# A change to a kernel

A Trainium2 kernel in raw Bass. Each change is traced through the code before it is run; then its result is given, and at the end why.

## The inputs

From the reference program:

~~~python
D_MODEL = 1024
BATCH = 1
SEQ = 512
DEPTH = 1
CONV_WIDTH = D_MODEL
CONV_KERNEL = 31
N_RET_HEADS = 8
RET_QK_DIM = D_MODEL // N_RET_HEADS
RET_V_DIM = 2 * RET_QK_DIM
RET_QK_WIDTH = N_RET_HEADS * RET_QK_DIM
RET_V_WIDTH = N_RET_HEADS * RET_V_DIM
RET_CHUNK = 128
ROPE_BASE = 10000.0
D_FF = 2816
FFN_CONV_KERNEL = 3
LN_EPS = 1e-5
DEEPNORM_ALPHA = (2.0 * DEPTH) ** 0.25
DEEPNORM_BETA = (8.0 * DEPTH) ** -0.25
N_MOD = 6
IN_SIZES = (RET_QK_WIDTH, RET_QK_WIDTH, RET_V_WIDTH, RET_V_WIDTH,
            CONV_WIDTH, CONV_WIDTH, D_MODEL, D_MODEL)
IN_WIDTH = sum(IN_SIZES)
IN_SPLITS = tuple(int(s) for s in np.cumsum(IN_SIZES)[:-1])
_first_inputs = first_inputs
_narrow_inputs = first_inputs
GRID_W = 64
CTX_LEN = 256
D_MIX = D_MODEL
HG_WIDTH = D_MIX // 2
HG_HEAD_DIM = 128
HG_HEADS = HG_WIDTH // HG_HEAD_DIM
ML_WIDTH = D_MIX - HG_WIDTH
ML_HEADS = 4
ML_V_DIM = ML_WIDTH // ML_HEADS
ML_QK_DIM = ML_V_DIM // 2
ML_QK_WIDTH = ML_HEADS * ML_QK_DIM
CONV_K = 3
def setup_inputs(seed=0):
    out = dict(first_inputs(seed))
    for name, value in second_inputs(seed + 1).items():
        if name != "x":
            out[name + "_2"] = value
    for name, value in third_inputs(seed + 2).items():
        if name != "x":
            out[name + "_3"] = value
    return out
def setup_inputs(seed=0):
    import zlib
    import numpy as np
    out = dict(_drawn_inputs(seed))
    spreads = {}
    factors = {'norm1_w_2': 3.003,
     'ml_conv_w_2': 7.916,
     'ml_conv_b_2': 115.197,
     'ml_norm_w_2': 5.507,
     'meta_tokens_3': 4.549,
     'attn_norm_g_3': 8.0,
     'mla_q_norm_g_3': 8.0,
     'w_uq_3': 3.714,
     'mla_kv_norm_g_3': 8.0,
     'ffn_norm_g_3': 8.0,
     'final_norm_g_3': 27.053}
    for name, (base, spread) in spreads.items():
        noise = np.random.default_rng([zlib.crc32(name.encode()), seed]).standard_normal(out[name].shape)
        drawn = base * np.exp(spread * noise) if base else spread * noise
        out[name] = jnp.asarray(drawn.astype(out[name].dtype))
    for name, factor in factors.items():
        out[name] = (out[name] * factor).astype(out[name].dtype)
    return out
~~~

## The kernel

This version passes the check below. Parts that the changes do not touch are left out, as marked.

~~~python
from contextlib import ExitStack
import numpy as np
import concourse.bass as bass
from concourse import mybir
F32 = mybir.dt.float32
F32R = mybir.dt.float32r
U8 = mybir.dt.uint8
I32 = mybir.dt.int32
ALU = mybir.AluOpType
ACT = mybir.ActivationFunctionType
AX = mybir.AxisListType
P = 128
D = 1024
DT = D // P
SEQ, CTX, META = 512, 256, 16
TOK = CTX + SEQ
LAT = CTX
FF = 2816
FT = FF // P
# ... lines 20 to 39 left out
RAW, PARTED = 3, 2
A_X = 0
A_XC = A_X + DT * SEQ
# ... lines 43 to 45 left out
A_S = A_LOW + PARTED * PIECE
ARENA = A_S + 32288
class Signal:
    def __init__(self, handle):
        self.sem, self.base = handle, 0
# ... lines 51 to 54 left out
class Arena:
    def __init__(self, below, above):
        self.below, self.above = below, above
# ... lines 58 to 62 left out
class Core:
    def __init__(self, nc, ctx, ap):
        self.nc, self.ap = nc, ap
        def sb(name, shape, dt=F32):
            return ctx.enter_context(nc.sbuf_tensor(name, shape, dt))
        def sig(name):
            self.signals.append(Signal(ctx.enter_context(nc.semaphore(name))))
            return self.signals[-1]
# ... lines 71 to 73 left out
        self.arena = Arena(sb("streams", [P, A_S]), sb("arena", [P, ARENA - A_S]))
# ... lines 75 to 77 left out
        self.vec = sb("vec", [P, NVEC])
        self.mod1 = sb("mod1", [P, 48])
        self.mod2 = sb("mod2", [P, 72, 2])
# ... lines 81 to 86 stand in the diff
        self.tri = sb("tri", [P, 2, P])
        self.rot32, self.rot96 = self.tri[:, 0, :], self.tri[:, 1, :]
        self.neg = sb("neg", [P, P])
        self.strip = sb("strip", [P, 4, P])
        self.sq = sb("sq", [P, 3, 512])
        self.rstd = sb("rstd", [P, 512])
        self.middle = self.rstd[:, 384:512]
# ... lines 94 to 99 stand in the diff
        self.X = self.a(A_X, DT, SEQ)
        self.XC = self.a(A_XC, DT, CTX)
        self.loaded = sig("loaded")
# ... lines 103 to 111 left out
        self.low_made = sig("low_made")
        self.piece_done = sig("piece_done")
        self.mod_done = sig("mod_done")
        self.bank_free = [sig(f"bank_free{b}") for b in range(8)]
        self.act_done = sig("act_done")
        self.dve_done = sig("dve_done")
        self.pe_done = sig("pe_done")
        self.parted = sig("parted")
        self.averaged = sig("averaged")
# ... lines 121 to 126 stand in the diff
        self.more = [sig(f"more{i}") for i in range(16)]
        self.bank_uses = [0] * 8
        self.bank_turn, self.bank_set = 0, range(8)
        self.pieces = []
# ... lines 131 to 136 left out
    def v(self, name, j=0, n=1):
        at = VEC_AT[name]
        return self.vec[:, at + j:at + j + n]
    def a(self, at, a, b):
        return self.arena[:, at:at + a * b].rearrange("p (a b) -> p a b", b=b)
    def as_terms(self, at, size):
        if (at, size) not in self.rounded:
            self.rounded[at, size] = self.nc.alloc_sbuf_tensor_at(f"terms_{at}_{size}", [P, size], F32R,
                                                                  offset=self.offset + 4 * at)
        return self.rounded[at, size]
    def r(self, at, a, b):
        return self.as_terms(at, a * b)[:, :].rearrange("p (a b) -> p a b", b=b)
    def take_bank(self):
        b = self.bank_set[self.bank_turn % len(self.bank_set)]
        self.bank_turn += 1
        self.bank_uses[b] += 1
        return b, self.bank_uses[b] - 1
# ... lines 154 to 156 left out
    def high(self, m):
        at = m % PARTED * PIECE
        return self.highs[:, at:at + self.pieces[self.dense_at[m]][1]]
    def low(self, m):
        at = m % PARTED * PIECE
        return self.lows[:, at:at + self.pieces[self.dense_at[m]][1]]
# ... lines 163 to 181 left out
    def make_high(self, act, m):
        if m >= len(self.dense_at):
            return
        n = self.dense_at[m]
        self.raw_there(act, n)
        if m >= PARTED:
            act.wait_ge(self.piece_done.sem, m - PARTED + 1)
        act.activation(self.high(m), self.raw(n), ACT.Copy).then_inc(self.high_made.sem, 1)
# ... lines 190 to 204 left out
    k.plan = {}
# ... lines 206 to 210 left out
    def dense(name, key=None, cuts=None, cols=P, tiles=None, mods=()):
        w = ap[name]
        tiles = tiles or range(w.shape[0])
        cuts = cuts or [(0, w.shape[2] // cols)]
        total, at = len(tiles) * len(cuts), 0
# ... lines 216 to 228 left out
        k.plan[key or name] = made
# ... lines 230 to 233 left out
    whole = [(0, 8), (8, 16), (16, 22)]
# ... lines 235 to 266 left out
    pieces, dense, counts = (), (), {}
    def sync(self, sp):
        pass
    def tensor(self, pe):
        pass
# ... lines 272 to 280 left out
class Modulation:
    def __init__(self, k, vector, out, junk):
        self.k, self.vector_of, self.out, self.junk = k, vector, out, junk
# ... lines 284 to 294 left out
    def before(self, dve, m):
        for q in self.k.rows_before[m] if m < len(self.k.rows_before) else ():
# ... lines 297 to 304 stand in the diff
        self.first, self.lead, self.last = first, None, None
        self.steps = len(self.tiles) // per
# ... lines 307 to 309 left out
        self.banks = [[k.take_bank() for _ in chunks] for _ in self.tiles]
# ... lines 311 to 317 left out
    def bank(self, n, c=0):
        a, b = self.chunks[c]
        return self.k.bank[self.banks[n][c][0]][:, :b - a]
    def free(self, n, c=0):
        return self.k.bank_free[self.banks[n][c][0]].sem, 1
    def evicted(self, eng, n, c=0):
        b, uses = self.banks[n][c]
        eng.wait_ge(self.k.bank_free[b].sem, uses + 1)
# ... lines 326 to 339 left out
    def tensor(self, pe):
        for i in range(self.steps):
            self.tensor_step(pe, i)
    def sweeps(self, pe):
        k, cols, norm, c = self.k, self.cols, self.paired, len(self.chunks) - 1
        pair = [(n, *self.tiles[n][0]) for n in range(2)]
        for n, m, _, _ in pair:
# ... lines 347 to 349 left out
        for n, m, _, kts in pair if c else ():
# ... lines 351 to 355 left out
        for n, m, _, kts in pair:
            pe.wait_ge(k.low_made.sem, m + 1)
            high, low = k.high(m), k.low(m)
# ... lines 359 to 364 left out
        for n, m, _, kts in pair:
# ... lines 366 to 370 left out
            mm.then_inc(k.piece_done.sem, 1)
    def three(self, pe, n, c, kk, kts):
        k, cols = self.k, self.cols
        m, _, _ = self.tiles[n][0]
        at, out = slice(kk * cols, (kk + 1) * cols), self.bank(n, c)
        x_high, x_low = self.src(kk, c)
        pe.matmul(out, k.high(m)[:, at], x_high, start=kk == 0, stop=False)
        pe.matmul(out, k.high(m)[:, at], x_low, start=False, stop=False)
        return pe.matmul(out, k.low(m)[:, at], x_high, start=False, stop=kk == kts - 1)
    def tensor_step(self, pe, i):
        k, cols = self.k, self.cols
# ... lines 382 to 388 stand in the diff
                    pe.wait_ge(k.bank_free[b].sem, uses)
            start, kts = self.tiles[n][0][1], self.tiles[n][-1][2]
            for m, a, b in self.tiles[n]:
                pe.wait_ge(k.low_made.sem, m + 1)
                high, low = k.high(m), k.low(m)
                for c in range(len(self.chunks)):
                    out = self.bank(n, c)
                    for kk in range(a, b):
                        if n == 0 and c == 0 and self.ready:
                            self.ready(pe, kk - start)
                        at = slice((kk - a) * cols, (kk - a + 1) * cols)
                        x_high, x_low = self.src(kk - start, c)
                        pe.matmul(out, high[:, at], x_high, start=kk == start, stop=False)
                        pe.matmul(out, high[:, at], x_low, start=False, stop=False)
                        mm = pe.matmul(out, low[:, at], x_high, start=False, stop=kk == kts - 1)
                mm.then_inc(k.piece_done.sem, 1)
    def some(self, pe, n, c, a, b, told=None):
        k, cols = self.k, self.cols
        m, _, kts = self.tiles[n][0]
        bank, uses = self.banks[n][c]
        if a == 0:
            if uses:
                pe.wait_ge(k.bank_free[bank].sem, uses)
            pe.wait_ge(k.low_made.sem, m + 1)
        high, low, out = k.high(m), k.low(m), self.bank(n, c)
        for kk in range(a, b):
            at = slice(kk * cols, (kk + 1) * cols)
            x_high, x_low = self.src(kk, c)
# ... lines 417 to 419 left out
        if b == kts:
            if c == len(self.chunks) - 1:
                mm.then_inc(k.piece_done.sem, 1)
# ... lines 423 to 427 left out
    def scalar_step(self, act, i):
        if self.lead:
            self.lead(act, i, self)
        for n in range(self.per * i, self.per * (i + 1)):
# ... lines 432 to 437 stand in the diff
    def vector(self, dve):
# ... lines 439 to 451 left out
class TokenDense(Dense):
    def __init__(self, k, name, src, rows, act, row=None, **rest):
        super().__init__(k, name, src, [(0, 512)] * len(rows), 1, act, **rest)
        self.rows, self.row = rows, row
    def bank(self, n, t=0):
        return self.k.bank[self.banks[n][t][0]][:self.rows[t], :]
    def tensor_step(self, pe, i):
        k = self.k
        for b, uses in self.banks[i]:
# ... lines 461 to 479 left out
def run(k, passes):
# ... lines 481 to 508 left out
    for p in in_turn():
# ... lines 510 to 516 stand in the diff
            squared = lambda j: early[j % len(early)]
        self.squared, self.slots = squared or (lambda j: k.sq[:, j % 3, :n]), nt if squared else 3
        self.gain, self.post, self.shift, self.parts, self.after = gain, post, shift, parts, after
# ... lines 520 to 523 left out
        self.sum_bank = k.take_bank()
        self.shifts = bool(post or shift)
# ... lines 526 to 537 stand in the diff
        w = self.strip
        for g in range(4):
# ... lines 540 to 542 left out
    def widen(self, pe, of, x):
        w = self.strip
        for g in range(4):
# ... lines 546 to 551 stand in the diff
        self.sums(pe)
        self.widened(pe)
    def bank_there(self, pe, of):
        if of[1]:
            pe.wait_ge(self.k.bank_free[of[0]].sem, of[1])
    def means_of(self, pe):
        k, nt = self.k, self.nt
# ... lines 559 to 568 left out
    def sums(self, pe):
        k, nt = self.k, self.nt
        self.bank_there(pe, self.sum_bank)
        for j in range(nt):
            if self.early:
                pe.wait_ge(*k.squared_early(j + 1))
            else:
                pe.wait_ge(*k.act_done(j + 1))
            self.by_strips(pe, self.sum_bank, self.squared(j), j == 0, j == nt - 1).then_inc(k.pe_done.sem, 1)
    def widened(self, pe):
        k = self.k
        pe.wait_ge(*k.inverted(1))
        self.widen(pe, self.sum_bank, k.rstd[:, :self.strip]).then_inc(k.widened.sem, 1)
    def scalar(self, act):
        if self.center:
# ... lines 584 to 589 stand in the diff
        act.wait_ge(*k.pe_done(1))
        if k.spread.base:
# ... lines 592 to 594 left out
    def early_square(self, act, j):
        k = self.k
        self.after(act, j)
        if j >= len(self.early):
            act.wait_ge(*k.pe_done(j - len(self.early) + 1))
        act.activation(self.squared(j), self.src(j), ACT.Square).then_inc(k.squared_early.sem, 1)
    def squares(self, act):
# ... lines 602 to 620 left out
    def shifted(self, act):
# ... lines 622 to 624 left out
        for j in range(self.nt):
            act.wait_ge(*k.dve_done(self.centred + 1 + j))
            bias = self.shift(j) if self.shift else 0.0
# ... lines 628 to 631 left out
            if self.parts:
                if self.post:
                    act.wait_ge(*k.act_done(done))
# ... lines 635 to 640 stand in the diff
        dve.wait_ge(*k.act_done((0 if self.early else self.nt) + self.act_each * (j + 1)))
        if self.shift and not self.post:
            ins = dve.scalar_tensor_tensor(low, self.whole(j), self.shift(j), high, ALU.add, ALU.subtract)
        else:
            ins = dve.tensor_tensor(low, self.whole(j), high, ALU.subtract)
        ins.then_inc(k.parted.sem, 1)
    def centring(self, dve):
        k = self.k
        dve.wait_ge(*k.spread(1))
        for j in range(self.nt):
            dve.tensor_tensor(self.whole(j), self.src(j), self.bank(self.mean_bank), ALU.subtract
                              ).then_inc(k.dve_done.sem, 1)
        dve.wait_ge(*k.dve_done(self.nt))
        dve.sem_inc(k.bank_free[self.mean_bank[0]].sem, 1)
    def inverse(self, dve):
        k, w = self.k, self.strip
        dve.wait_ge(*k.rooted(1))
        dve.reciprocal(k.rstd[:, :w], k.rstd[:, :w]).then_inc(k.inverted.sem, 1)
# ... lines 659 to 665 stand in the diff
                ins = dve.scalar_tensor_tensor(self.whole(j), x, self.gain(j), rstd, ALU.mult, ALU.mult)
            else:
                ins = dve.tensor_tensor(self.whole(j), x, rstd, ALU.mult)
# ... lines 669 to 676 stand in the diff
    def vector(self, dve):
        if self.center:
# ... lines 679 to 681 left out
    def high_ready(self, eng, j):
        eng.wait_ge(*self.k.act_done(self.act_each * (j + 1 - self.nt)))
    def ready(self, eng, j):
        if self.parts:
            eng.wait_ge(*self.k.parted(j + 1 - self.nt))
        elif self.shifts:
# ... lines 688 to 693 stand in the diff
        self.squares_at = k.a(A_XC, heads, 512)
        self.banks = [k.take_bank() for _ in range(heads)]
        n = heads
        self.counts = {k.act_done: n, k.pe_done: n, k.rooted: n, k.inverted: n, k.widened: n, k.dve_done: 2 * n}
    def sums(self, pe):
        k = self.k
        for h, (b, uses) in enumerate(self.banks):
            if uses:
                pe.wait_ge(k.bank_free[b].sem, uses)
            pe.wait_ge(*k.act_done(h + 1))
            for g in range(4):
                mm = pe.matmul(k.bank[b][32 * g:32 * g + 32, :P], k.mean[:, 2, 0:32],
                               self.squares_at[:, h, g * P:(g + 1) * P], start=True, stop=True)
            mm.then_inc(k.pe_done.sem, 1)
    def widened(self, pe):
        k = self.k
        for h, (b, _) in enumerate(self.banks):
            pe.wait_ge(*k.inverted(h + 1))
            for g in range(4):
                mm = pe.matmul(k.bank[b][:, g * P:(g + 1) * P], k.strip[:, g, :], k.rstd[:, h * P:(h + 1) * P],
                               start=True, stop=True)
            mm.then_inc(k.widened.sem, 1)
    def squares(self, act):
# ... lines 717 to 722 left out
        for h, (b, _) in enumerate(self.banks):
# ... lines 724 to 740 left out
        for h, (b, _) in enumerate(self.banks):
# ... lines 742 to 745 left out
        for h, (b, _) in enumerate(self.banks):
            dve.wait_ge(*k.dve_done(self.heads + h + 1))
            dve.sem_inc(k.bank_free[b].sem, 1)
    def tensor(self, pe):
        self.sums(pe)
        self.widened(pe)
# ... lines 752 to 761 left out
    def __init__(self, k, src, parts, nt, after=None):
        self.k, self.src, self.parts, self.nt, self.after = k, src, parts, nt, after
        self.counts = {k.act_done: nt, k.parted: nt}
# ... lines 765 to 778 left out
        self.k, self.dense, self.norm, self.at = k, dense, norm, at
        self.counts = {s: dense.counts.get(s, 0) + norm.counts.get(s, 0) for s in (*dense.counts, *norm.counts)}
# ... lines 781 to 803 left out
    def tensor(self, pe):
        self.woven(pe, self.steps_of["pe"], self.dense.tensor_step)
# ... lines 806 to 827 left out
LAT_ONLY = [(0, SEQ)]
class Start(Pass):
    def __init__(self, k):
        self.k = k
        self.counts = {k.loaded: 16 * 8, k.x_loaded: 32, k.c_loaded: 16, k.c_made: 1, k.constants: 9}
# ... lines 833 to 839 left out
        tiles = slice(n * half, n * half + n)
# ... lines 841 to 875 left out
    def __init__(self, k, whole, gain, shift, parts):
        super().__init__(k, lambda j: k.X[:, j, :], whole, DT, SEQ, 0, LN_EPS, True, gain, None, shift, parts)
        self.counts[k.gained] = 2
    def sync(self, sp):
        self.k.fetch_to(sp, self.k.dense_at[PARTED - 1])
    def tensor(self, pe):
        pe.wait_ge(*self.k.x_loaded(0))
        pe.wait_ge(*self.k.constants(0))
        super().tensor(pe)
# ... lines 885 to 920 left out
    def __init__(self, k):
        self.k, self.taken = k, 0
# ... lines 923 to 960 left out
def to_tiles(k, name, src, chunks, func, dst, bias=None, ready=None, beside=None, paired=None):
# ... lines 962 to 966 left out
    return Dense(k, name, src, chunks, 1, act_evict, ready=ready, beside=beside, paired=paired)
class RowParts(Pass):
    def __init__(self, k):
        self.k, self.counts = k, {k.act_done: 1, k.constants: 3}
# ... lines 971 to 994 left out
    sums = value_sums(k)
# ... lines 996 to 1006 left out
    def __init__(self, k, done):
        self.k, self.done, self.counts = k, done, {k.loaded: 16}
# ... lines 1009 to 1073 left out
        self.counts = {self.swapped: n, self.folded: 4 * n, self.roped: 2 * n, self.scored: 4 * n,
                       self.weighted: 4 * n, self.summed: n, self.squared: 2 * n, self.copied: n, self.varied: n,
                       self.rooted: n, self.inverted: n, self.widened: n, self.normed: n, self.tabled: 16 * n}
        self.qk = k.a(B1_QK, 16, 512)
        self.decay = k.a(B1_DECAY, 2, 512)
        self.at = [0, 512, 896, 1152]
# ... lines 1080 to 1083 left out
        at = self.at[j]
# ... lines 1085 to 1088 left out
        bank, col = self.where[j]
# ... lines 1090 to 1213 left out
    def __init__(self, k, retention):
        self.k, self.retention, self.counts = k, retention, {k.c_loaded: 32, k.c_made: 2}
# ... lines 1216 to 1228 left out
    def __init__(self, k, down):
        self.k, self.down, self.counts = k, down, {k.c_loaded: 16, k.c_made: 1}
# ... lines 1231 to 1242 left out
    def __init__(self, k):
        self.k, self.counts = k, {k.gained: 2}
# ... lines 1245 to 1252 left out
    r, low, high = k.a(B1_QK, 16, 512), k.r(B1_QK, 16, 512), k.r(B1_V, 16, 512)
# ... lines 1254 to 1257 left out
    def lows(dve, i):
        dve.wait_ge(*k.act_done(i + 1))
        dve.tensor_tensor(low[:, i, :], r[:, i, :], high[:, i, :], ALU.subtract).then_inc(k.parted.sem, 1)
# ... lines 1261 to 1277 left out
def retention_out(k):
    gate = k.a(B1_GB, DT, 512)
    r_high, r_low = k.r(B1_V, 16, 512), k.r(B1_QK, 16, 512)
    high, low = k.r(B1_HIGH, DT, 512), k.r(B1_LOW, DT, 512)
    def act_evict(act, i, d):
        act.wait_ge(*k.dve_done(i + 1))
        act.activation(high[:, i, :], k.X[:, i, :], ACT.Copy).then_inc(k.act_done.sem, 1)
    def lows(dve, i):
        dve.wait_ge(*k.act_done(i + 1))
        dve.tensor_tensor(low[:, i, :], k.X[:, i, :], high[:, i, :], ALU.subtract).then_inc(k.parted.sem, 1)
    def dve_evict(dve, i, d):
# ... lines 1289 to 1298 left out
def residual(k, name, src, chunks, gate, alpha=1.0, ready=None, reloaded=False, x=None, squares=None):
# ... lines 1300 to 1302 left out
    def act_evict(act, i, d):
        if i == 0:
            if reloaded:
                act.wait_ge(*k.x_loaded(0))
# ... lines 1307 to 1330 stand in the diff
    return made
def behind(k, dense_squares, norm):
    dense_squares.append(norm)
    return norm
# ... lines 1335 to 1340 stand in the diff
    def scalar(self, act):
        k = self.k
        act.wait_ge(*k.parted(0))
        act.dma_start(k.X, k.ap["x_t"].rearrange("(k p) t -> p k t", p=P)).then_inc(k.x_loaded.sem, 16)
def conv_up(k, src, parts, norm):
    y = k.stage
    def lows(dve, i):
        dve.wait_ge(*k.act_done(4 * i + 4))
        dve.tensor_tensor(parts(i)[1], y[:, i % 2, 0, :512], parts(i)[0], ALU.subtract).then_inc(k.parted.sem, 1)
    def act_evict(act, i, d):
        if i >= 2:
            act.wait_ge(*k.parted(i - 1))
        for g in range(2):
            d.done(act, 2 * i + g)
            act.activation(y[:, i % 2, g, :512], d.bank(2 * i + g), ACT.Identity, bias=k.v("ffn_b", 2 * i + g),
                           scale=k.v("ffn_w", 6 * i + 3 * g + 2)).then_inc(k.act_done.sem, 1)
# ... lines 1357 to 1360 left out
    def dve_evict(dve, i, d):
# ... lines 1362 to 1366 left out
        for g in range(2):
            dve.wait_ge(*k.dve_done(3 * i + g + 1))
            out = y[:, i % 2, g, 2:512]
            dve.scalar_tensor_tensor(out, d.bank(2 * i + g)[:, :510], k.v("ffn_w", 6 * i + 3 * g), out,
                                     ALU.mult, ALU.add).then_inc(*d.free(2 * i + g))
# ... lines 1372 to 1375 left out
        dve.tensor_tensor(y[:, i % 2, 0, :512], y[:, i % 2, 0, :512], y[:, i % 2, 1, :512], ALU.mult
                          ).then_inc(k.dve_done.sem, 1)
        if i == FT - 1:
# ... lines 1379 to 1385 stand in the diff
    def whole(i):
        return k.stage[:, i % 2, :, :].rearrange("p a b -> p (a b)")
    def lows(dve, i):
        dve.wait_ge(*k.act_done(i + 1))
        dve.tensor_tensor(parts(i)[1], whole(i)[:, :total], parts(i)[0], ALU.subtract).then_inc(k.parted.sem, 1)
# ... lines 1391 to 1396 stand in the diff
        for c in range(nch):
# ... lines 1398 to 1403 stand in the diff
            d.evicted(dve, 2 * i, c)
            dve.tensor_tensor(s, s, d.bank(2 * i + 1, c), ALU.mult).then_inc(*d.free(2 * i + 1, c))
        if i:
# ... lines 1407 to 1413 stand in the diff
    def sync(self, sp):
# ... lines 1415 to 1417 left out
def terms(k, high_at, low_at, n, width):
    high, low = k.r(high_at, n, width), k.r(low_at, n, width)
    return lambda j: (high[:, j, :], low[:, j, :])
def block_one(k):
# ... lines 1422 to 1435 left out
    whole = k.a(B1_V, DT, SEQ)
# ... lines 1437 to 1476 left out
    centred = k.a(B1_HIDDEN, DT, SEQ)
    second = Norm(k, lambda j: k.X[:, j, :], lambda j: centred[:, j, :], DT, SEQ, 0, LN_EPS, True,
                  lambda j: k.gain[:, 1, j:j + 1], None, lambda j: k.mod1[:, 24 + j:25 + j], h, ln1.ready)
    hidden = terms(k, B1_HIDDEN, B1_HIDDEN + FT * SEQ, FT, SEQ)
    up = conv_up(k, h_src, hidden, second)
# ... lines 1482 to 1509 left out
ML_RUN = A_XC
# ... lines 1511 to 1520 left out
LAST_HIDDEN = A_S + 8192
BOTH = [(0, CTX), (CTX, TOK)]
class SecondGains(Pass):
    def __init__(self, k, rows, a, b, gains, gates):
        self.k, self.rows, self.a, self.b, self.gains, self.gates = k, rows, a, b, gains, gates
        self.counts = {k.gained: 2}
# ... lines 1527 to 1532 left out
        for at, w in self.gains:
            ins = dve.scalar_tensor_tensor(k.gain[:, at, :], k.mod2[:, 24 * (at // 2) + 8:24 * (at // 2) + 16, w], 1.0,
                                           k.v(f"norm{at // 2 + 1}", 0, 8), ALU.add, ALU.mult)
        for at, t, w in self.gates:
# ... lines 1537 to 1560 left out
    gated, ready, scored, merged, turned, turn_copied, kv_done, states, summed, taken, placed = k.more[0:11]
# ... lines 1562 to 1582 left out
    def bank(n, lev):
        return B[(8 * n + lev) % 3]
# ... lines 1585 to 1773 left out
        self.tiles = [(d, i) for d in (self.of_keys, self.of_queries, self.of_gates) for i in range(d.steps)]
# ... lines 1775 to 1780 left out
    def low(self, gp, n):
        d, i = self.tiles[n]
        d.gpsimd_step(gp, i)
# ... lines 1784 to 1792 left out
        at = ML_QX + 512 * t if t < 2 else ML_X + 512 * (t - 2)
# ... lines 1794 to 1809 left out
    def there(self, eng):
        for t in range(2):
            for c in range(2):
                self.of_keys.evicted(eng, t, c)
# ... lines 1814 to 1842 left out
        at = ML_DIAG + P * (9 * t + tap)
# ... lines 1844 to 1851 left out
        bank, uses = self.banks[t]
# ... lines 1853 to 1861 left out
        bank, _ = self.banks[t]
# ... lines 1863 to 1867 left out
    def __init__(self, k, gates, heads, chain, inputs):
        self.k, self.gates, self.heads, self.chain, self.inputs = k, gates, heads, chain, inputs
        self.counts = dict(heads.counts)
        self.counts.update({chain.smoothed: 3, chain.folded: 2, chain.scanned: 10, k.loaded: 16,
                            inputs.tapped: 24, inputs.weights_made: 2, inputs.queries_in: 2})
        inputs.banks = [k.take_bank() for _ in range(2)]
# ... lines 1874 to 1880 left out
    def tensor(self, pe):
        self.heads.sums(pe)
        self.gates.tensor(pe)
        self.heads.widened(pe)
        for t in range(2):
            self.inputs.smoothed(pe, t)
# ... lines 1887 to 1911 left out
    sums = k.arena[:, ML_RUN:ML_RUN + 2 * TOK].rearrange("p (d t) -> p d t", t=TOK)
# ... lines 1913 to 1915 left out
    def __init__(self, k):
        self.k = k
        self.raw, self.sums, self.top = gate_rows(k)
        self.soft = k.a(ML_SOFT, 2, TOK)
        self.ones = k.arena[:, ML_ONES:ML_ONES + TOK]
        self.smoothed, self.folded, self.scanned = k.more[0:3]
# ... lines 1922 to 1934 left out
        act.activation(soft, soft, ACT.Exp, scale=-1.0).then_inc(self.smoothed.sem, 1)
        act.wait_ge(*self.smoothed(2))
        act.activation(soft, soft, ACT.Ln, bias=1.0).then_inc(self.smoothed.sem, 1)
# ... lines 1938 to 1951 left out
        ones, sums, top, scanned = self.ones, self.sums, self.top, self.scanned
# ... lines 1953 to 1985 left out
    spread, negated, clipped, weighed, scored, probed, summed, saved, bounded, inverted, widened, finished, placed = \
# ... lines 1987 to 2181 left out
    meta, whole = k.a(A_XC, DT, META), k.a(A_XC + 256, DT, META)
    high, low = k.r(B3_HIGH, DT, META + SEQ), k.r(B3_LOW, DT, META + SEQ)
# ... lines 2184 to 2187 left out
    def __init__(self, k):
        self.k, self.counts = k, {k.loaded: 16, k.c_loaded: 64}
# ... lines 2190 to 2203 left out
def block_two(k, before, down_one):
    parts = [(k.r(at, DT, n), k.r(at + DT * n, DT, n)) for at, n in ((B2_CTX, CTX), (B2_LAT, SEQ))]
# ... lines 2206 to 2214 left out
    def modulated(m, at, c, after, whole, early=None):
        n = SEQ if c else CTX
        whole = k.a(whole, DT, n)
# ... lines 2218 to 2249 left out
    passes.append(to_tiles(k, "w_f2", src, BOTH, ACT.Copy, lambda i, c: fpre[:, i, slice(*BOTH[c])],
                           ready=lambda pe, kk: pe.wait_ge(*k.parted(kk + 1 - DT))))
# ... lines 2252 to 2263 left out
    hidden = terms(k, LAST_HIDDEN, LAST_HIDDEN + FT * SEQ, FT, SEQ)
    first = Halves(k, lambda j: outs[j], h, HEADS2)
    heads = HeadNorms(k, k.a(ML_OUT, HEADS2, 512), "ml_norm", k.a(ML_O, HEADS2, 512), HEADS2)
    halves = Halves(k, lambda j: outs[HEADS2 + j], lambda j: h(HEADS2 + j), HEADS2, heads.ready)
# ... lines 2268 to 2277 stand in the diff
    slots = [k.arena[:, A_XC + 512 * j:A_XC + 512 * (j + 1)] for j in (1, 2, 3)] + [k.sq[:, j, :] for j in (1, 2, 0)]
    slots += [k.arena[:, at:at + 512] for at in (ARENA - 1040, ARENA - 528)]
# ... lines 2280 to 2289 left out
KEYS = [(0, META)] + [(a, a + P) for a in QUERY]
# ... lines 2291 to 2345 left out
    def bias(self, b):
        at = A3_BIAS + BIAS_AT[b]
        return self.k.arena[:, at:at + WIDTH[b]]
# ... lines 2349 to 2432 left out
        def there(tile, c=0):
            dense, i = self.tiles[tile]
            return lambda eng, j: dense.evicted(eng, i + j, c)
# ... lines 2436 to 2745 left out
    def __init__(self, k):
        self.k, self.counts = k, {k.loaded: 32}
# ... lines 2748 to 2751 left out
    def tensor(self, pe):
        pe.wait_ge(*self.k.loaded(32))
class Over(Pass):
    def __init__(self, mixing):
        self.mixing = mixing
    def tensor(self, pe):
        self.mixing.over(pe)
def block_three(k, before):
# ... lines 2760 to 2780 left out
    def pair(h):
# ... lines 2782 to 2797 left out
    normed = k.a(LAST_HIDDEN, DT, SEQ)
    hidden = terms(k, LAST_HIDDEN, LAST_HIDDEN + FT * SEQ, FT, SEQ)
# ... lines 2800 to 2809 stand in the diff
    return [halves, mixed, middle, up, down, final]
class Store(Pass):
    def __init__(self, k, last, out):
        self.k, self.last, self.out = k, last, out
    def sync(self, sp):
        k = self.k
        rows = self.out.rearrange("(k p) t -> p k t", p=P)
        for j in range(DT):
            self.last.ready(sp, j)
            sp.dma_start(rows[:, j, :], k.X[:, j, :]).then_inc(k.stored.sem, 16)
# ... lines 2820 to 3004 left out
~~~

## The check

Each version is built for the chip and then run in the instruction-level simulator with its race detector on. The run must end, and the outputs must be finite and agree with the reference within bounds. A version can fail by a data race, a semaphore race, a deadlock, NaN or inf, wrong values, a read of memory that it has not written, or a refusal by the build. The simulator fills memory that was never written with NaN and refuses most reads of bytes that still belong to an earlier tile.

## Change 1, to the kernel above

~~~diff
--- before.py
+++ after.py
@@ -81,6 +81,7 @@
         self.gain = sb("gain", [P, 8, DT])
         self.eps = sb("eps", [P, 2])
         self.unused = sb("unused", [P, 1])
+        self.bent = sb("bent", [P, 4])
         self.ident = sb("ident", [P, P])
         self.rot = sb("rot", [P, P])
         self.masks = sb("masks", [P, 16, P], U8)
@@ -94,6 +95,7 @@
         at = nc.sbuf_base
         self.stage = sb("stage", [P, 2, 2, 516])
         self.stage_r = nc.alloc_sbuf_tensor_at("stage_r", [P, 2064], F32R, offset=at)
+        self.shift_r = self.as_terms(ARENA - 1056, 2 * DT)[:, :].rearrange("p (a b) -> p a b", b=2)
         self.row, self.row_r = self.arena.above[:, ARENA - A_S - 2048:], self.as_terms(ARENA - 2048, 2048)
         self.highs, self.lows = self.as_terms(A_HIGH, PARTED * PIECE), self.as_terms(A_LOW, PARTED * PIECE)
         self.bank = [ctx.enter_context(nc.psum_tensor(f"bank{i}", [P, 512], F32)) for i in range(8)]
@@ -121,6 +123,14 @@
         self.spread = sig("spread")
         self.rooted = sig("rooted")
         self.squared_early = sig("squared_early")
+        self.ahead_high = sig("ahead_high")
+        self.ahead_low = sig("ahead_low")
+        self.roots_kept = sig("roots_kept")
+        self.shift_high = sig("shift_high")
+        self.shift_parted = sig("shift_parted")
+        self.shift_summed = sig("shift_summed")
+        self.ahead_gated = sig("ahead_gated")
+        self.ahead_made = sig("ahead_made")
         self.inverted = sig("inverted")
         self.widened = sig("widened")
         self.stored = sig("stored")
@@ -297,8 +307,10 @@
             self.row(dve, q)
 class Dense(Pass):
     def __init__(self, k, name, src, chunks, per=1, act=None, dve=None, counts=None, ready=None, first=None,
-                 beside=None, paired=None):
-        self.beside, self.paired = beside, paired
+                 beside=None, paired=None, ahead=None):
+        self.beside, self.paired, self.ahead = beside, paired, ahead
+        if ahead:
+            ahead.dense = self
         self.k, self.src, self.chunks, self.per = k, src, chunks, per
         self.tiles = k.plan[name]
         self.act_evict, self.dve_evict, self.counts, self.ready = act, dve, counts or {}, ready
@@ -382,7 +394,7 @@
         if self.paired and i == 0:
             self.sweeps(pe)
         for n in range(self.per * i, self.per * (i + 1)):
-            if self.paired and n < 2:
+            if self.paired and n < 2 or self.ahead and n < self.ahead.tiles:
                 continue
             for b, uses in self.banks[n]:
                 if uses:
@@ -432,6 +444,8 @@
             for m, _, _ in self.tiles[n]:
                 if self.last and m == self.tiles[-1][-1][0]:
                     self.last(act)
+                if self.ahead and m + PARTED in self.ahead.after_tile.values():
+                    continue
                 self.k.make_high(act, m + PARTED)
         if self.act_evict:
             self.act_evict(act, i, self)
@@ -510,7 +524,7 @@
         pass
 class Norm(Pass):
     def __init__(self, k, src, whole, nt, n, mean, eps, center, gain=None, post=None, shift=None, parts=None,
-                 after=None, squared=None, early=None):
+                 after=None, squared=None, early=None, ahead=None):
         self.k, self.src, self.whole, self.nt, self.n, self.center = k, src, whole, nt, n, center
         self.early, self.lows_last = early, False
         if early:
@@ -526,12 +540,15 @@
         self.means = 1 if center else 0
         self.centred = nt if center else 0
         self.act_each = (1 if post or not parts else 0) + (1 if parts else 0) if self.shifts or parts else 0
+        self.ahead = ahead
         self.counts = {k.pe_done: self.means + nt, k.act_done: nt + nt * self.act_each,
                        k.dve_done: self.centred + nt, k.parted: nt if parts else 0,
                        k.rooted: 1, k.inverted: 1, k.widened: 1, k.averaged: self.means, k.spread: self.means}
         if early:
             self.counts[k.squared_early] = nt
             self.counts[k.act_done] -= nt
+        if ahead:
+            self.counts.update(ahead.counts)
     def bank(self, of):
         return self.k.bank[of[0]][:, :self.n]
     def by_strips(self, pe, of, x, start, stop):
@@ -546,6 +563,9 @@
             mm = pe.matmul(self.k.bank[of[0]][:, g * w:(g + 1) * w], self.k.strip[:, g, :], x, start=True, stop=True)
         return mm
     def tensor(self, pe):
+        if self.ahead:
+            self.ahead.tensor(pe, self)
+            return
         if self.center:
             self.means_of(pe)
             self.means_widened(pe)
@@ -584,6 +604,8 @@
             self.averages(act)
         self.squares(act)
         self.root(act)
+        if self.ahead:
+            self.ahead.keep_roots(act, self)
         self.shifted(act)
     def averages(self, act):
         k = self.k
@@ -635,6 +657,8 @@
                 act.activation(self.parts(j)[0], self.whole(j), ACT.Identity, bias=0.0 if self.post else bias
                                ).then_inc(k.act_done.sem, 1)
                 done += 1
+            if self.ahead:
+                self.ahead.next_high(act, j)
     def lows(self, dve, j):
         k = self.k
         high, low = self.parts(j)
@@ -659,7 +683,12 @@
     def scaling(self, dve):
         k, nt = self.k, self.nt
         rstd = self.bank(self.sum_bank)
-        dve.wait_ge(*k.widened(1))
+        if self.ahead:
+            rstd = k.rstd[:, :]
+            dve.wait_ge(*k.roots_kept(1))
+            dve.sem_inc(k.bank_free[self.sum_bank[0]].sem, 1)
+        else:
+            dve.wait_ge(*k.widened(1))
         for j in range(nt):
             x = self.whole(j) if self.center else self.src(j)
             if self.gain:
@@ -669,8 +698,9 @@
             ins.then_inc(k.dve_done.sem, 1)
             if self.parts and j >= 1 and not self.lows_last:
                 self.lows(dve, j - 1)
-        dve.wait_ge(*k.dve_done(self.centred + nt))
-        dve.sem_inc(k.bank_free[self.sum_bank[0]].sem, 1)
+        if not self.ahead:
+            dve.wait_ge(*k.dve_done(self.centred + nt))
+            dve.sem_inc(k.bank_free[self.sum_bank[0]].sem, 1)
         if self.parts:
             for j in range(0 if self.lows_last else nt - 1, nt):
                 self.lows(dve, j)
@@ -688,6 +718,98 @@
             eng.wait_ge(*self.k.act_done(j + 1 - self.nt))
         else:
             eng.wait_ge(*self.k.dve_done(j + 1 - self.nt))
+class Ahead:
+    def __init__(self, k, name, x, gain, parts, tiles, shift=None):
+        self.k, self.x, self.gain, self.parts, self.shift = k, x, gain, parts, shift
+        self.tiles, self.dense = tiles, None
+        self.pieces = [t[0][0] for t in k.plan[name][:tiles + PARTED]]
+        self.after_tile = dict(zip((1, 4, 7), self.pieces[PARTED:2 * tiles - 1 if tiles > 2 else 2 * PARTED]))
+        self.counts = {k.ahead_high: DT, k.ahead_low: DT, k.roots_kept: 1}
+        if shift:
+            self.shift_banks = [k.take_bank() for _ in range(tiles // 2)]
+            self.counts.update({k.shift_high: 1, k.shift_parted: 1, k.shift_summed: tiles // 2})
+    def high(self, act, j):
+        act.activation(self.parts(j)[0], self.x(j), ACT.Identity, scale=self.gain(j)).then_inc(self.k.ahead_high.sem, 1)
+    def low(self, dve, j):
+        k = self.k
+        dve.wait_ge(*k.ahead_high(j + 1))
+        high, low = self.parts(j)
+        dve.scalar_tensor_tensor(low, self.x(j), self.gain(j), high, ALU.mult, ALU.subtract).then_inc(k.ahead_low.sem, 1)
+    def shift_highs(self, act):
+        if self.shift:
+            act.activation(self.k.shift_r[:, :, 0], self.shift, ACT.Copy).then_inc(self.k.shift_high.sem, 1)
+    def shift_lows(self, dve):
+        k = self.k
+        if self.shift:
+            dve.wait_ge(*k.shift_high(1))
+            dve.tensor_tensor(k.shift_r[:, :, 1], self.shift, k.shift_r[:, :, 0], ALU.subtract
+                              ).then_inc(k.shift_parted.sem, 1)
+    def some(self, pe, n, a, b):
+        k, d = self.k, self.dense
+        m, c = self.pieces[n], len(d.chunks) - 1
+        high, low, out = k.high(m), k.low(m), d.bank(n, c)
+        if a == 0:
+            bank, uses = d.banks[n][c]
+            if uses:
+                pe.wait_ge(k.bank_free[bank].sem, uses)
+            pe.wait_ge(k.low_made.sem, m + 1)
+        for kk in range(a, b):
+            if n == 0:
+                pe.wait_ge(*k.ahead_low(kk + 1))
+            x_high, x_low = self.parts(kk)
+            at = slice(kk * P, (kk + 1) * P)
+            pe.matmul(out, high[:, at], x_high, start=kk == 0, stop=False)
+            pe.matmul(out, high[:, at], x_low, start=False, stop=False)
+            mm = pe.matmul(out, low[:, at], x_high, start=False, stop=kk == DT - 1)
+        if b < DT:
+            return
+        if self.shift:
+            bank, uses = self.shift_banks[n // 2]
+            if n == 0:
+                pe.wait_ge(*k.shift_parted(1))
+            if n % 2 == 0 and uses:
+                pe.wait_ge(k.bank_free[bank].sem, uses)
+            out = k.bank[bank][:, n % 2 * 2:n % 2 * 2 + 2]
+            for kk in range(DT):
+                at = slice(kk * P, (kk + 1) * P)
+                pe.matmul(out, high[:, at], k.shift_r[:, kk, :], start=kk == 0, stop=False)
+                mm = pe.matmul(out, low[:, at], k.shift_r[:, kk, :], start=False, stop=kk == DT - 1)
+        mm.then_inc(k.piece_done.sem, 1)
+    def tensor(self, pe, norm):
+        self.some(pe, 0, 0, 2)
+        norm.sums(pe)
+        self.some(pe, 0, 2, 5)
+        norm.widened(pe)
+        self.some(pe, 0, 5, DT)
+        for n in range(1, self.tiles):
+            self.some(pe, n, 0, DT)
+    def keep_roots(self, act, norm):
+        k = self.k
+        act.wait_ge(*k.widened(1))
+        act.activation(k.rstd[:, :], norm.bank(norm.sum_bank), ACT.Copy).then_inc(k.roots_kept.sem, 1)
+    def next_high(self, act, j):
+        if j in self.after_tile:
+            self.k.make_high(act, self.after_tile[j])
+    def there(self, eng, n):
+        eng.wait_ge(self.k.piece_done.sem, self.pieces[n] + 1)
+    def scaled(self, dve, n, out):
+        self.there(dve, n)
+        dve.tensor_tensor(out, self.dense.bank(n, len(self.dense.chunks) - 1), self.k.rstd[:, :], ALU.mult
+                          ).then_inc(*self.dense.free(n, len(self.dense.chunks) - 1))
+    def sum_shift(self, dve, pair):
+        k = self.k
+        if self.shift:
+            bank, _ = self.shift_banks[pair]
+            self.there(dve, 2 * pair + 1)
+            dve.tensor_reduce(k.bent[:, 2 * pair:2 * pair + 2], k.bank[bank][:, 0:4].rearrange("p (a b) -> p a b", b=2),
+                              AX.X, ALU.add).then_inc(k.shift_summed.sem, 1)
+            dve.wait_ge(*k.shift_summed(pair + 1))
+            dve.sem_inc(k.bank_free[bank].sem, 1)
+    def bias(self, eng, n):
+        if not self.shift:
+            return 0.0
+        eng.wait_ge(*self.k.shift_summed(n // 2 + 1 - self.tiles // 2))
+        return self.k.bent[:, n:n + 1]
 class HeadNorms(Pass):
     def __init__(self, k, out, weight, gate, heads):
         self.k, self.out, self.weight, self.gate, self.heads = k, out, weight, gate, heads
@@ -1307,24 +1429,38 @@
             for n in range(DT):
                 act.activation(tile(n, 0), tile(n, 0), ACT.Copy, scale=alpha).then_inc(k.act_done.sem, 1)
     def act_square(act, i, d):
+        ahead = squares[0].ahead
         if i:
             squares[0].early_square(act, i - 1)
+            if ahead:
+                ahead.high(act, i - 1)
+        elif ahead:
+            ahead.shift_highs(act)
         if i == DT - 1:
             k.roots_next(act)
     def act_last(act):
         squares[0].early_square(act, DT - 1)
+        if squares[0].ahead:
+            squares[0].ahead.high(act, DT - 1)
     def act_roots(act, i, d):
         if alpha != 1.0:
             act_evict(act, i, d)
         if i == DT - 2 and squares is None:
             k.roots_next(act)
     def dve_evict(dve, i, d):
+        ahead = squares[0].ahead if squares else None
+        if ahead and i:
+            ahead.low(dve, i - 1)
+        elif ahead:
+            ahead.shift_lows(dve)
         d.done(dve, i)
         if alpha != 1.0:
             dve.wait_ge(*k.act_done(i + 1))
         for c in reversed(range(nch)):
             dve.scalar_tensor_tensor(tile(i, c), d.bank(i, c), gate(i, c) if gate else 1.0, tile(i, c),
                                      ALU.mult, ALU.add).then_inc(*d.free(i, c))
+        if ahead and i == DT - 1:
+            ahead.low(dve, i)
     made = Dense(k, name, src, chunks, 1, act_roots, dve_evict, {k.act_done: DT} if alpha != 1.0 else None, ready)
     if squares is not None:
         made.lead, made.last = act_square, act_last
@@ -1335,6 +1471,11 @@
 def staged_slots(k):
     staged = k.stage[:, :, :, :].rearrange("p a b c -> p (a b c)")
     return [staged[:, 512 * j:512 * (j + 1)] for j in range(4)] + [k.sq[:, j, :] for j in (1, 2, 0)]
+def last_hidden(k, gain, name, shift=None):
+    high = k.r(LAST_HIDDEN + (FT - DT) * SEQ, DT, SEQ)
+    low = k.r(LAST_HIDDEN + (2 * FT - DT) * SEQ, DT, SEQ)
+    slots = staged_slots(k) + [k.arena[:, LAST_HIDDEN + DT * SEQ:LAST_HIDDEN + (DT + 1) * SEQ]]
+    return Ahead(k, name, lambda j: k.X[:, j, :], gain, lambda j: (high[:, j, :], low[:, j, :]), 4, shift), slots
 class Reload(Pass):
     def __init__(self, k):
         self.k, self.counts = k, {k.x_loaded: 16}
@@ -1379,7 +1520,7 @@
             lows(dve, i)
     return Dense(k, "w_up", src, LAT_ONLY, 2, act_evict, dve_evict,
                  {k.act_done: 4 * FT, k.dve_done: 3 * FT, k.parted: FT}, paired=norm)
-def swiglu(k, name, src, chunks, parts, n, norm):
+def swiglu(k, name, src, chunks, parts, n, norm, ahead=None):
     widths = [b - a for a, b in chunks]
     at = [sum(widths[:c]) for c in range(len(chunks))]
     nch, total = len(chunks), sum(widths)
@@ -1391,6 +1532,13 @@
     def act_evict(act, i, d):
         if i >= 2:
             act.wait_ge(*k.parted(i - 1))
+        if ahead and 2 * i < ahead.tiles:
+            s = whole(i)[:, :total]
+            d.evicted(act, 2 * i)
+            act.activation(s, s, ACT.Silu, bias=ahead.bias(act, 2 * i)).then_inc(k.ahead_gated.sem, 1)
+            act.wait_ge(*k.ahead_made(i + 1))
+            act.activation(parts(i)[0], s, ACT.Copy).then_inc(k.act_done.sem, 1)
+            return
         d.done(act, 2 * i)
         for c in range(nch):
             act.activation(whole(i)[:, at[c]:at[c] + widths[c]], d.bank(2 * i, c), ACT.Silu).then_inc(*d.free(2 * i, c))
@@ -1398,6 +1546,18 @@
             d.evicted(act, 2 * i + 1, c)
         act.activation(parts(i)[0], whole(i)[:, :total], ACT.Copy).then_inc(k.act_done.sem, 1)
     def dve_evict(dve, i, d):
+        if ahead and 2 * i < ahead.tiles:
+            s, up = whole(i)[:, :total], k.sq[:, i % 2, :]
+            ahead.scaled(dve, 2 * i, s)
+            ahead.sum_shift(dve, i)
+            ahead.scaled(dve, 2 * i + 1, up)
+            dve.wait_ge(*k.ahead_gated(i + 1))
+            d.evicted(dve, 2 * i + 1)
+            dve.scalar_tensor_tensor(s, up, ahead.bias(dve, 2 * i + 1), s, ALU.add, ALU.mult
+                                     ).then_inc(k.ahead_made.sem, 1)
+            if i:
+                lows(dve, i - 1)
+            return
         d.done(dve, 2 * i + 1)
         for c in range(nch):
             s = whole(i)[:, at[c]:at[c] + widths[c]]
@@ -1407,7 +1567,10 @@
             lows(dve, i - 1)
         if i == n - 1:
             lows(dve, i)
-    return Dense(k, name, src, chunks, 2, act_evict, dve_evict, {k.act_done: n, k.parted: n}, paired=norm)
+    counts = {k.act_done: n, k.parted: n}
+    if ahead:
+        counts.update({k.ahead_gated: ahead.tiles // 2, k.ahead_made: ahead.tiles // 2})
+    return Dense(k, name, src, chunks, 2, act_evict, dve_evict, counts, paired=None if ahead else norm, ahead=ahead)
 class LoadContext(Pass):
     def __init__(self, k):
         self.k, self.counts = k, {k.loaded: 16}
@@ -2268,10 +2431,11 @@
     of_out, of_down = [], []
     out = residual(k, "w_out2", lambda kk, c: h(kk), LAT_ONLY, lambda n, c: k.mod2[:, 40 + n:41 + n, 0], 1.0,
                    parted_before(k, DT), squares=of_out)
+    ahead, slots = last_hidden(k, lambda j: k.gain[:, 4, j:j + 1], "ffn2_w1", k.mod2[:, 48:56, 0])
     third = behind(k, of_out, Norm(k, lambda j: k.X[:, j, :], lambda j: normed[:, j, :], DT, SEQ, 0, RMS_EPS, False,
                                    lambda j: k.gain[:, 4, j:j + 1], None, lambda j: k.mod2[:, 48 + j:49 + j, 0], h,
-                                   out.evicted, early=staged_slots(k)))
-    up = swiglu(k, "ffn2_w1", lambda kk, c: h(kk), LAT_ONLY, hidden, FT, third)
+                                   out.evicted, early=slots, ahead=ahead))
+    up = swiglu(k, "ffn2_w1", lambda kk, c: h(kk), LAT_ONLY, hidden, FT, third, ahead)
     down = residual(k, "ffn2_w2", lambda kk, c: hidden(kk), LAT_ONLY, lambda n, c: k.gain[:, 7, n:n + 1], 1.0,
                     parted_before(k, FT), squares=of_down)
     meta = Beside(k, down, meta_norm(k), sums=4, squares=2, root=4, inverse=4, widened=5, shifted=5, scaling=5)
@@ -2800,10 +2964,11 @@
     halves = Halves(k, lambda j: out[:, j, :], h, DT)
     of_mixed, of_down = [], []
     mixed = residual(k, "w_o3", lambda kk, c: h(kk), LAT_ONLY, None, 1.0, parted_before(k, DT), squares=of_mixed)
+    ahead, slots = last_hidden(k, lambda j: k.v("ffn_norm", j), "w_gu3")
     middle = behind(k, of_mixed, Norm(k, lambda j: k.X[:, j, :], lambda j: normed[:, j, :], DT, SEQ, 0, RMS_EPS, False,
                                       lambda j: k.v("ffn_norm", j), parts=h, after=mixed.evicted,
-                                      early=staged_slots(k)))
-    up = swiglu(k, "w_gu3", lambda kk, c: h(kk), LAT_ONLY, hidden, FT, middle)
+                                      early=slots, ahead=ahead))
+    up = swiglu(k, "w_gu3", lambda kk, c: h(kk), LAT_ONLY, hidden, FT, middle, ahead)
     down = residual(k, "w_down3", lambda kk, c: hidden(kk), LAT_ONLY, None, 1.0, parted_before(k, FT), squares=of_down)
     final = behind(k, of_down, Norm(k, lambda j: k.X[:, j, :], lambda j: k.X[:, j, :], DT, SEQ, 0, RMS_EPS, False,
                                     lambda j: k.v("fnorm3", j), after=down.evicted, early=staged_slots(k)))
~~~

### Trace

1. The hunks, in the diff's order.
 - Core: `bent` [P,4]; `shift_r`, 16 F32R words at ARENA-1056; eight signals.
 - Dense: takes `ahead`, sets `ahead.dense`; `tensor_step` skips tiles n < `ahead.tiles`; `scalar_step` skips `make_high` for pieces in `after_tile`.
 - Norm: takes `ahead`, adds `ahead.counts`, and delegates `tensor`. It calls `keep_roots` and `next_high`; `scaling` reads `k.rstd` and frees the sum bank early.
 - New class Ahead: highs, lows, four tiles of matmuls, shift sums in two banks, a bias read.
 - residual: calls `shift_highs`, `high`, `shift_lows`, `low`.
 - `last_hidden`: places the parts in hidden tiles 14 to 21, plus one extra slot.
 - swiglu: new eviction for i = 0 and 1; `ahead_gated` and `ahead_made` counts; `paired=None`.
 - block_two passes a shift; block_three does not.

2. Addresses. LAST_HIDDEN = A_S+8192 and hidden takes 2·22·512 = 22528 words, so it ends at A_S+30720. ARENA-1056 = A_S+31232, and `shift_r` ends at ARENA-1040, where the later slot `(ARENA - 1040, ARENA - 528)` begins. There is no overlap among these. `k.row` covers ARENA-2048 to ARENA and does contain `shift_r`; the users of these bytes in block two are left out. The parts take tiles 14 to 21 of the high and low halves, `normed` takes tiles 0 to 7 of the high half, and the new slot takes tile 8. All are disjoint. Slots number 4+3+1 = 8 = nt, so `early_square` reuses none. `as_terms` is already called on the next constructor line, so its state exists.

3. The residual pass. For i = 1..7 ACT runs `early_square(act, i - 1)`, whose `self.after(act, j)` waits for the DVE eviction of tile i-1, and then `ahead.high(act, i - 1)`; `act_last` does tile 7. DVE at i runs `ahead.low(dve, i - 1)` before its own tile, and at i = 7 also low 7 after it. Does DVE wait on something behind itself? Low 0 at i = 1 waits for high 0, which needs only DVE tile 0. Low 7 needs high 7, which needs the tile 7 eviction, already issued. It closes. `X` tile i-1 is read by DVE after `ahead_high`, which itself follows the completed eviction, so the read is ordered. The gain operand comes from an earlier gains pass or from `vec`.

4. Signal bases. `k.ahead_high` is counted in the norm's `counts`, while the increments come one pass earlier, as with `squared_early`. The base stays B during the residual pass, so `ahead_high(j + 1)` is B+j+1, and the norm pass reads `ahead_low(kk + 1)` at the same base. `shift_high(1)` and `shift_parted(1)` are alike. This group agrees.

5. PE in the norm pass. `some(pe,0,0,2)`, the sums, `some(0,2,5)`, `widened`, `some(0,5,8)`, then tiles 1 to 3. Each tile has its own bank. In a shift bank, tile 0 writes columns 0:2 and tile 1 columns 2:4. The second `start` clears has_written bits of that bank and not data, as the Trainium skill's PSUM page states, and the first group is already closed. Data survives.

6. Weight pieces. `pieces` has 6 entries p0..p5; `pieces[2:7]` gives p2..p5, and the zip with (1, 4, 7) keeps p2, p3, p4. `scalar_step` in the up pass skips p2, p3, p4 for n = 0, 1, 2 and makes p5 at n = 3. Every piece is made once and in order. Making p2 at j = 1 waits for tile 0's matmuls, which need `inverted` and `shift_parted`, both earlier. p3 at j = 4 waits for tile 1, and tile 2 needs p2, already made. p4 at j = 7 waits for tile 2. No cycle.

7. Roots. PE reads `k.rstd` in `widened`; ACT waits `widened(1)` and then overwrites all 512 columns; DVE waits `roots_kept(1)`, frees the bank and reads `rstd`. The bank's last reader, the ACT copy, has finished by then. It closes.

8. The up pass, i = 0. DVE: `scaled(dve, 0, s)` waits for piece p0, reads the bank and `rstd`, and writes the stage. Then `sum_shift(dve, 0)` waits for p1, reduces into `bent[:, 0:2]` with `.then_inc(k.shift_summed.sem, 1)`, and issues `dve.wait_ge(*k.shift_summed(pair + 1))`. Against which base?
 Ahead's counts hold `k.shift_summed: tiles // 2` = 2, and `self.counts.update(ahead.counts)` places them in the norm. The body of `run` is left out, but printed lines fix the convention. `Norm.ready` is used from the following pass with `parted(j + 1 - self.nt)`, so the base has advanced by the norm's counts when a later pass is built. swiglu's own `k.act_done(i + 1)` in `lows` starts afresh there for the same reason.

9. Numbers. block_two alone passes a shift, so `shift_summed` starts at 0 and its base in the up pass is 2. `sum_shift(0)` increments it to 1 and then waits for 2+0+1 = 3. The only incrementing line is the `tensor_reduce` in `sum_shift`, on DVE itself. The second one is at i = 1, behind this wait on the same queue, and would give only 2. The value 3 is never reached.
 Could the base instead be 0 here? Then `bias` would be wrong: `shift_summed(n // 2 + 1 - self.tiles // 2)` gives base-1 for n = 0 and base for n = 2, which means 1 and 2 exactly when the base is 2. Both calls stand in the same pass and the same `dve_evict`, so they share one base, and the two offsets disagree by 2. The Signal convention supports `bias`.

10. What follows on the other engines. ACT at i = 0 passes `evicted` and its bias wait (value 1), runs Silu, increments `ahead_gated`, and waits `ahead_made(1)`, which DVE increments after the blocked wait. PE has finished tiles 0 to 3 and can go on only until it needs banks that DVE must free. Everything stops behind DVE.

11. Remaining places. `scaled(dve, 2i+1, up)` writes `k.sq[:, i % 2, :]`, used earlier as a square slot; PE's sums have read those slots before `widened`, and tile completion is awaited first. In block_three `self.shift` is None, so `sum_shift` does nothing and `bias` returns 0.0. `ahead_gated` and `ahead_made` are counted in the up Dense itself, so `i + 1` is right for them. The `shift_r` operands are F32R, match the F32R weights, and have two columns. `bent` holds 16 bytes per partition; the SBUF total cannot be formed from the printed lines.

12. Weighing. The `shift_summed(pair + 1)` wait in the up pass of block two is certain on every schedule: it asks for 3 of a semaphore that stands at 1, and only its own engine could raise it. Nothing printed before it races or reads unwritten bytes; the only open point is who last used the bytes under `shift_r`. The forecast is a hang in the second block's final feed-forward.

Verdict before the run: it deadlocks (chance of passing: 4 in 100).

### Result

The version failed with a data race.

~~~text
RaceCondition: Single-core race (core 0)
READ(terms_17408_4096_55) without proper synchronization with prior op WRITE(terms_17408_4096_55) which is DVE instruction #1742, but this READ is only synchronized with DVE instructions through #1741.
Prior Instruction I-23496 : DVE TensorScalarPtr wait:S[act_done]>=319 out=[dt.float32r@terms_17408_4096_55_set+3072:[[4096, 128], [1, 512]]] in=[dt.float32@arena_set+11264:[[32288, 128], [1, 512]], dt.float32@mod2_set+108:[[144, 128], [2, 1]], dt.float32r@terms_13312_4096_54_set+3072:[[4096, 128], [1, 512]]] op0=AluOpType.add reverse0=False op1=AluOpType.subtract reverse1=False apply_transpose=False is_tensor_scalar_addr=False is_scalar_tensor_tensor=True is_tensor_tensor_scan=False negate_second_output=False  update:S[parted]++1
Current Instruction I-19712 :  PE Matmult out=[dt.float32@bank3_set:[[512, 128], [1, 512]]] in=[dt.float32r@terms_17408_4096_55_set+3072:[[4096, 128], [1, 512]], dt.float32r@terms_9216_2048_52_set+1792:[[2048, 128], [1, 128]]] start_tensor_calc=False stop_tensor_calc=False tile_size=(128, 128) tile_position=(0, 0) 
~~~

## Trying a fix

DVE #1742 is `lows(6)` of the norm `third`: it writes low tile 6 (offset 3072) and increments `parted`. PE reads that tile as `x_low` in the up pass, and is ordered only behind #1741, the scaling of tile 7. That order comes from ACT, which makes the third skipped piece at j = 7, after `dve_done` for tile 7; tile 4 waits for that piece's `low_made` and for its bank, but not for `parted`. The change set `paired=None if ahead else norm` and gave no `ready`, and `tensor_step` asks `ready` only at n == 0, a skipped tile. The repair can supply a `parted` wait per kk at the first tile that reads `h`. `tensor_step` serves both blocks. Separately, step 9's base slip in `sum_shift` still asks for 3 where 1 is due.

~~~diff
--- before.py
+++ after.py
@@ -407,5 +407,5 @@
                     out = self.bank(n, c)
                     for kk in range(a, b):
-                        if n == 0 and c == 0 and self.ready:
+                        if n == (self.ahead.tiles if self.ahead else 0) and c == 0 and self.ready:
                             self.ready(pe, kk - start)
                         at = slice((kk - a) * cols, (kk - a + 1) * cols)
@@ -804,5 +804,5 @@
             dve.tensor_reduce(k.bent[:, 2 * pair:2 * pair + 2], k.bank[bank][:, 0:4].rearrange("p (a b) -> p a b", b=2),
                               AX.X, ALU.add).then_inc(k.shift_summed.sem, 1)
-            dve.wait_ge(*k.shift_summed(pair + 1))
+            dve.wait_ge(*k.shift_summed(pair + 1 - self.tiles // 2))
             dve.sem_inc(k.bank_free[bank].sem, 1)
     def bias(self, eng, n):
@@ -1571,5 +1571,6 @@
     if ahead:
         counts.update({k.ahead_gated: ahead.tiles // 2, k.ahead_made: ahead.tiles // 2})
-    return Dense(k, name, src, chunks, 2, act_evict, dve_evict, counts, paired=None if ahead else norm, ahead=ahead)
+    return Dense(k, name, src, chunks, 2, act_evict, dve_evict, counts, ready=norm.ready if ahead else None,
+                 paired=None if ahead else norm, ahead=ahead)
 class LoadContext(Pass):
     def __init__(self, k):
~~~

Tile 4 now waits for each `parted` increment before its matmuls; each follows the matching high part, and no norm low waits for tile 4, so no cycle forms. With the base at 2, `sum_shift` asks for 1 and then 2, matching `bias`. No count or space changes. The risk is what the first failure hid: the new evictions, and block three, where the parts overlay bytes whose last users are left out. A pass is more likely than not. Chance of passing: 77 in 100.

The patched version passed the check.

The passing run bears out the added `parted` waits and, with them, the corrected `shift_summed` base; none of the patch's three hunks ran alone, and the patched version was not run on a chip. The patch cures the fault: each wait covers a part that tile 4 reads, in both blocks, and nothing of the change is given up. The try's release of PE through `low_made` rests on left-out lines, so that link is only likely.

## Why change 1 failed

The deciding rule, that a read on one engine needs proper synchronization with the write on another, is in the message. The Trainium skill's architecture page calls unsynchronised access between engines a real hazard, so a chip could multiply stale lows. Before the change, `paired=norm` made `sweeps` run ahead of the other tiles; most of its wait lines are not printed, so it is only likely that they covered these lows.

The trace in hindsight. No step followed `paired=None`, though step 1 listed it. Step 5 stopped PE after tiles 0 to 3, which read Ahead's own parts, and step 10 let PE "go on" without asking what tile 4 reads. Step 12's "Nothing printed before it races" was false, and so was its claim that the bytes under `shift_r` were "the only open point".

Steps 8 and 9 reasoned that DVE would block in `sum_shift`. The failing run stopped at the race, so that hang is reasoned and not observed. The patched version subtracts `self.tiles // 2` there, as `bias` does, and its pass agrees with their reading of the base.

Step 12 also ranked wrongly. With a full `bank_set`, two shift banks, one sum bank and four tile banks make seven, so tile 4 could take the eighth without any up-pass eviction. PE could thus reach the unordered read even while DVE was blocked.

To carry over. When a change drops a helper such as `paired`, with the `sweeps` that it runs, or skips the first tiles, find the wait that made the operands ready for the remaining tiles, and check that such a wait still comes before the first read of them.
